# A change to a kernel

A Trainium2 kernel in raw Bass. Each change is traced through the code before it is run; then its result is given, and at the end why.

## The inputs

From the reference program:

~~~python
D_MODEL = 1024
BATCH = 1
SEQ = 1024
DEPTH = 1
MEM_LEN = 256
D_MIX = D_MODEL
SB_HEAD_DIM = 64
SB_WIDTH = D_MIX // 2
SB_HEADS = SB_WIDTH // SB_HEAD_DIM
POOL_WIDTH = D_MIX - SB_WIDTH
POOL_WINDOWS = (2, 4, 8, 16)
POOL_GROUPS = len(POOL_WINDOWS)
POOL_GROUP_DIM = POOL_WIDTH // POOL_GROUPS
IN_COLS = 3 * SB_WIDTH + POOL_WIDTH
Q_BLOCK = 128
MEM_HEADS = 4
MEM_HEAD_DIM = D_MODEL // MEM_HEADS
D_FF = 256 * ((8 * D_MODEL // 3 + 255) // 256)
FFN_RESIDUAL_WEIGHT = 0.5
EPS = 1e-6
kernel_name = "hybrid_stickbreaking_pool_macaron_layer"
_drawn_inputs = setup_inputs
def setup_inputs(seed: int = 0) -> dict:
    key = jax.random.key(seed)
    ks = jax.random.split(key, 24)
    def dense(k, shape, fan_in):
        return jax.random.normal(k, shape, jnp.float32) * fan_in ** -0.5
    def gain(k, shape):
        return 1.0 + 0.02 * jax.random.normal(k, shape, jnp.float32)
    L, D = DEPTH, D_MODEL
    return {
        "x": jax.random.normal(ks[0], (BATCH, SEQ, D), jnp.float32),
        "mem": jax.random.normal(ks[1], (BATCH, MEM_LEN, D), jnp.float32),
        "ffn1_norm": gain(ks[2], (L, D)),
        "ffn1_w_gate": dense(ks[3], (L, D, D_FF), D),
        "ffn1_w_up": dense(ks[4], (L, D, D_FF), D),
        "ffn1_w_down": dense(ks[5], (L, D_FF, D), D_FF),
        "mix_norm": gain(ks[6], (L, D)),
        "w_in": dense(ks[7], (L, D, IN_COLS), D),
        "w_pool": dense(ks[8], (L, POOL_GROUPS, POOL_GROUP_DIM, POOL_GROUP_DIM), POOL_GROUP_DIM),
        "pool_scale": gain(ks[9], (L, POOL_WIDTH)),
        "w_out": dense(ks[10], (L, D_MIX, D), D_MIX),
        "mem_q_norm": gain(ks[11], (L, D)),
        "mem_kv_norm": gain(ks[12], (L, D)),
        "mem_w_q": dense(ks[13], (L, D, D), D),
        "mem_w_kv": dense(ks[14], (L, D, 2 * D), D),
        "mem_w_o": dense(ks[15], (L, D, D), D),
        "ffn2_norm": gain(ks[16], (L, D)),
        "ffn2_w_gate": dense(ks[17], (L, D, D_FF), D),
        "ffn2_w_up": dense(ks[18], (L, D, D_FF), D),
        "ffn2_w_down": dense(ks[19], (L, D_FF, D), D_FF),
        "final_norm": gain(ks[20], (D,)),
    }
def setup_inputs(seed=0):
    import zlib
    import numpy as np
    out = dict(_drawn_inputs(seed))
    spreads = {}
    factors = {'ffn1_norm': 6.43,
     'mix_norm': 4.202,
     'pool_scale': 5.936,
     'mem_q_norm': 8.0,
     'mem_kv_norm': 8.0,
     'ffn2_norm': 22.798,
     'final_norm': 8.691}
    for name, (base, spread) in spreads.items():
        noise = np.random.default_rng([zlib.crc32(name.encode()), seed]).standard_normal(out[name].shape)
        drawn = base * np.exp(spread * noise) if base else spread * noise
        out[name] = __import__('jax').numpy.asarray(drawn.astype(out[name].dtype))
    for name, factor in factors.items():
        out[name] = (out[name] * factor).astype(out[name].dtype)
    return out
~~~

## The kernel

This version passes the check below. Parts that the changes do not touch are left out, as marked.

~~~python
from contextlib import ExitStack
import concourse.bass as bass
from concourse import mybir
ALU = mybir.AluOpType
ACT = mybir.ActivationFunctionType
F32 = mybir.dt.float32
F32R = mybir.dt.float32r
AX_X = mybir.AxisListType.X
P = 128
HALF = 512
EPS = 1e-6
POOL_WINDOWS = (2, 4, 8, 16)
PAD = max(POOL_WINDOWS)
def layer_program(nc, x, mem, ffn1_norm, ffn1_w_gate, ffn1_w_up, ffn1_w_down, mix_norm, w_in, w_pool,
                  pool_scale, w_out, mem_q_norm, mem_kv_norm, mem_w_q, mem_w_kv, mem_w_o,
                  ffn2_norm, ffn2_w_gate, ffn2_w_up, ffn2_w_down, final_norm, out):
    _, SEQ, D = x.shape
    MEM = mem.shape[1]
    F = ffn1_w_gate.shape[2]
    DC = D // P
    TC = SEQ // P
    HT = HALF // P
    FC = F // P
    GROUPS = FC // 2
    MC = MEM // P
    SBW = D // 2
    HEADS = SBW // 64
    SB_SCALE = 64 ** -0.5
    MHEADS = 4
    HD = D // MHEADS // P
    MEM_SCALE = (D // MHEADS) ** -0.5
    NG = len(POOL_WINDOWS)
    assert D == 1024 and SEQ == 2 * HALF and GROUPS % 2 == 1 and MC == 2
    ctx = ExitStack()
    with ctx:
        def sb(name, shape, dt=F32, into=ctx):
            return into.enter_context(nc.sbuf_tensor(name, shape, dt))
        def sem(name):
            return ctx.enter_context(nc.semaphore(name))
        def shared(name, kib, *sets):
            made = {}
            for tensors in sets:
                with ExitStack() as scope:
                    for n, shape, dt in tensors:
                        made[n] = sb(n, shape, dt, scope)
            sb(name, [P, kib * 256], F32)
            return made
        xT = sb("xT", [P, DC, SEQ])
        act_hi = sb("act_hi", [P, DC, SEQ], F32R)
        act_lo = sb("act_lo", [P, DC, SEQ], F32R)
        ident = sb("ident", [P, P])
# ... lines 52 to 95 left out
                    [("mq_hi", [P, DC, HALF], F32R), ("mq_lo", [P, DC, HALF], F32R)])
        r3 = shared("region3", 16,
                    [("pooled", [P, NG, SEQ], F32)],
                    [("mk_hi", [P, DC, MEM], F32R), ("mk_lo", [P, DC, MEM], F32R)])
        r4 = shared("region4", 36,
                    [("u", [P, PAD + SEQ], F32), ("s0", [P, PAD + SEQ], F32), ("s1", [P, PAD + SEQ], F32),
                     ("pool_hi", [P, 2, HALF], F32R), ("pool_lo", [P, 2, HALF], F32R),
                     ("wp_raw", [P, NG, P], F32), ("wp_hi", [P, NG, P], F32R), ("wp_lo", [P, NG, P], F32R),
                     ("stage_hi", [P, 2, HALF], F32R), ("stage_lo", [P, 2, HALF], F32R),
                     ("head_mean", [P, PAD], F32)],
                    [("beta", [P, 2, SEQ], F32), ("rest", [P, 2, SEQ], F32),
                     ("aT_hi", [P, TC, 2 * P], F32R), ("aT_lo", [P, TC, 2 * P], F32R)],
                    [("mv_hi", [P, MC, D], F32R), ("mv_lo", [P, MC, D], F32R),
                     ("prob", [P, 2, HT, MEM], F32),
                     ("pT_hi", [P, MC, HALF], F32R), ("pT_lo", [P, MC, HALF], F32R)])
# ... lines 111 to 113 left out
        v_hi, v_lo = r2["v_hi"], r2["v_lo"]
# ... lines 115 to 119 left out
        pool_hi, pool_lo = r4["pool_hi"], r4["pool_lo"]
        wp_raw, wp_hi, wp_lo = r4["wp_raw"], r4["wp_hi"], r4["wp_lo"]
        stage_hi, stage_lo = r4["stage_hi"], r4["stage_lo"]
        beta, rest, aT_hi, aT_lo = r4["beta"], r4["rest"], r4["aT_hi"], r4["aT_lo"]
        mv_hi, mv_lo, prob, pT_hi, pT_lo = r4["mv_hi"], r4["mv_lo"], r4["prob"], r4["pT_hi"], r4["pT_lo"]
        mstat = sb("mstat", [P, 2, 4, HT])
        mvar = sb("mvar", [P, 8, MC])
        fstat = sb("fstat", [P, 8, TC])
        q_spill_hi = nc.dram_tensor("q_spill_hi", [SBW, SEQ], F32).ap()
        q_spill_lo = nc.dram_tensor("q_spill_lo", [SBW, SEQ], F32).ap()
        k_spill_hi = nc.dram_tensor("k_spill_hi", [SBW, SEQ], F32).ap()
        k_spill_lo = nc.dram_tensor("k_spill_lo", [SBW, SEQ], F32).ap()
        ps = ctx.enter_context(nc.psum_tensor("ps", [P, 8, HALF], F32))
# ... lines 133 to 156 left out
        BANKS = 4
        LAST = 2 * DC * (GROUPS - 1)
# ... lines 159 to 164 left out
        s_pl_hi, s_pl = sem("s_pl_hi"), sem("s_pl")
        s_spill = [sem("s_spill0"), sem("s_spill1")]
        s_stack = [sem("s_stack0"), sem("s_stack1")]
        s_z, s_sig, s_mask, s_scan, s_a = sem("s_z"), sem("s_sig"), sem("s_mask"), sem("s_scan"), sem("s_a")
        s_aT_ps, s_aT_hi, s_aT = sem("s_aT_ps"), sem("s_aT_hi"), sem("s_aT")
        s_o, s_o_hi, s_o_free = sem("s_o"), sem("s_o_hi"), sem("s_o_free")
        b_in = [sem("b_in0"), sem("b_in1")]
# ... lines 172 to 183 left out
        def tok(half):
            return slice(half * HALF, (half + 1) * HALF)
        def cols(w, n):
            return w[:, n * P:(n + 1) * P].rearrange("(c p) m -> p c m", p=P)
        def plain(ap):
            return ap.bitcast(F32)
        wi = w_in[0]
        A_TILES = ([("u", g, cols(wi, 3 * SBW // P + g)) for g in range(NG)]
# ... lines 192 to 195 left out
        for n, (kind, j, _) in enumerate(A_TILES):
# ... lines 197 to 201 left out
        A_PROJ, A_U = len(A_UNITS), 2 * NG
        A_UNITS += [(None, "pool", g, half) for g in range(NG) for half in range(2)]
        mk_w, mv_w = mem_w_kv[0][:, 0:D], mem_w_kv[0][:, D:2 * D]
        B_TILES = [(kind, j, cols(w, j)) for kind, w in (
# ... lines 206 to 208 left out
        def tiles(kind, lo, hi):
            return [("tile", B0[kind] + j) for j in range(lo, hi)]
        def xn_steps(q, lo, hi):
            return [("xn", q, c) for c in range(lo, hi)]
        B_STEPS = tiles("out", 0, 1) + [("mem_rms",)] + tiles("out", 1, 3) + [("memT",)] + tiles("out", 3, DC)
# ... lines 214 to 216 left out
        B_STEPS += xn_steps(5, 0, 2) + tiles("mk", 6, 7) + xn_steps(5, 2, 4) + tiles("mk", 7, 8)
        B_STEPS += xn_steps(5, 4, 8) + tiles("mv", 0, DC) + tiles("q0", 0, DC)
        for h in range(MHEADS):
            B_STEPS += [("S", 0, h)] + tiles("q1", HD * h, HD * (h + 1)) + [("PV", 0, h)]
        for h in range(MHEADS):
            B_STEPS += [("S", 1, h)] + tiles("o0", HD * h, HD * (h + 1)) + [("PV", 1, h)]
        B_STEPS += tiles("o1", 0, 1) + [("tot", 6)] + tiles("o1", 1, 2) + [("bc", 6)]
        for j in range(2, DC - 2):
            B_STEPS += xn_steps(6, 2 * j - 4, 2 * j - 2) + tiles("o1", j, j + 1)
        B_STEPS += tiles("o1", DC - 2, DC)
        b_first, b_hi_of, n_units, n_hi, b_through = {}, {}, 0, 0, [0] * len(B_TILES)
        for step in B_STEPS:
# ... lines 229 to 239 left out
        ADDS = ("out", "o0", "o1")
        def add_halves(kind):
            return (0, 1) if kind == "out" else (int(kind[1]),)
        def pv_step(w):
            return ("PV", w // MHEADS, w % MHEADS)
        def tail_steps(q):
            steps = []
            for k in range(2 * DC):
                steps.append(("add", k))
                if k == DC + 1:
                    steps.append(("tot", q))
                if k == DC + 3:
                    steps.append(("bc", q))
                if k >= DC + 4:
                    steps.append(("xn", q, k - DC - 4))
            return steps + [("xn", q, c) for c in (4, 5)] + [("tot", q + 1)] + [("xn", q, c) for c in (6, 7)]
        M = HEADS * TC
        W = M // 2
        block = ctx.enter_context(nc.Block())
        @block.sync
        def _(sp):
            for i, w in enumerate((ffn1_norm, mix_norm, mem_q_norm, mem_kv_norm, ffn2_norm)):
# ... lines 262 to 268 left out
                def gate_up(c, first=False):
                    if not first:
                        sp.wait_ge(F_.gate_lo, c)
                    sp.dma_start(gate_raw[:], F_.gate[:, bass.ds(c * P, P)]
                                 .rearrange("(c p) m -> p c m", p=P)).then_inc(F_.gate_in, 16)
                    if not first:
                        sp.wait_ge(F_.up_lo, c)
                    sp.dma_start(up_raw[:], F_.up[:, bass.ds(c * P, P)]
                                 .rearrange("(c p) m -> p c m", p=P)).then_inc(F_.up_in, 16)
                def down(c, first=False):
                    if not first:
                        sp.wait_ge(F_.down_lo, c)
                    sp.dma_start(down_raw[:], F_.down[bass.ds(c * P, P), :]).then_inc(F_.down_in, 16)
# ... lines 282 to 346 left out
        def _(pool):
            pool.memset(ident[:], 0.0).then_inc(s_const, 1)
            pool.wait_ge(s_const, 1)
            pool.affine_select(out=ident[:], in_=ident[:], compare_op=ALU.not_equal, fill=1.0, base=0,
                               pattern=[[-1, P]], channel_multiplier=1).then_inc(s_const, 1)
            pool.memset(ones[:], 1.0).then_inc(s_const, 1)
            for t in range(PAD):
                pool.memset(recip_count[:, t:t + 1], 1.0 / (t + 1)).then_inc(s_counts, 1)
            def sum_squares(q, c, nth=None):
                nth = DC * q + c if nth is None else nth
                pool.wait_ge(s_sq, nth + 1)
                if c == 0:
                    if q >= 2:
                        pool.wait_ge(s_tot, q - 1)
                    pool.tensor_copy(ssq[:, tok(q % 2)], sq[:, nth % 2]).then_inc(s_ssq, 1)
                else:
                    pool.wait_ge(s_ssq, nth)
                    pool.tensor_tensor(ssq[:, tok(q % 2)], ssq[:, tok(q % 2)], sq[:, nth % 2],
                                       ALU.add).then_inc(s_ssq, 1)
            for q in range(4):
                for c in range(DC):
                    sum_squares(q, c)
            pool.wait_ge(f1.out_done, 2 * DC * GROUPS)
            for buf in (u, s0, s1):
                pool.memset(buf[:, 0:PAD], 0.0).then_inc(s_pads, 1)
            pool.wait_ge(s_pads, 3)
            links = 0
            for g, w in enumerate(POOL_WINDOWS):
                pool.wait_ge(a_free, 2 * (g + 1))
                if g:
                    pool.wait_ge(s_pooled, g)
                src, step, k = u, 1, 0
                while step < w:
                    dst = (s0, s1)[k % 2]
                    ins = pool.tensor_tensor(dst[:, PAD:], src[:, PAD:], src[:, PAD - step:PAD + SEQ - step],
                                             ALU.add)
                    step, src, k = 2 * step, dst, k + 1
                    if step < w:
                        links += 1
                        ins.then_inc(s_pchain, 1)
                        pool.wait_ge(s_pchain, links)
                    else:
                        ins.then_inc(s_wsum, 1)
            for m in range(M):
                diagonal = slice((m % TC) * P, (m % TC + 1) * P)
                pool.wait_ge(s_sig, 2 * (m + 1))
                for buf, fill in ((rest, 1.0), (beta, 0.0)):
                    pool.affine_select(out=buf[:, m % 2, diagonal], in_=buf[:, m % 2, diagonal],
                                       compare_op=ALU.is_gt, fill=fill, base=0, pattern=[[-1, P]],
                                       channel_multiplier=1).then_inc(s_mask, 1)
            for c in range(DC):
                for q in (4, 5):
                    sum_squares(q, c, nth=DC * 4 + 2 * c + q - 4)
            for q in (6, 7):
                for c in range(DC):
                    sum_squares(q, c)
        @block.tensor
        def _(pe):
            def three(to, w_hi, w_lo, m_hi, m_lo, first, last):
                pe.matmul(to, w_lo, m_hi, start=first, stop=False)
                pe.matmul(to, w_hi, m_lo, start=False, stop=False)
                return pe.matmul(to, w_hi, m_hi, start=False, stop=last)
            def norm_tot(q):
                pe.wait_ge(s_ssq, DC * (q + 1) if q != 4 else DC * 6 - 1)
                half = q % 2
                for j in range(HT):
                    mm = pe.matmul(ps[:, half, 2 * j:2 * j + 2],
                                   ssq[:, half * HALF + j * P:half * HALF + (j + 1) * P],
                                   ones[:, 0:2], start=True, stop=True)
                mm.then_inc(s_tot, 1)
            def norm_bc(q):
                pe.wait_ge(s_diag, q + 1)
                pe.matmul(ps[:, 2 + q % 2, :], ones[:], diag[:], start=True, stop=True).then_inc(s_bc, 1)
# ... lines 420 to 451 left out
                def gate_up(c):
                    for which in range(2):
                        for half in range(2):
                            product(c, which, half)
# ... lines 456 to 482 left out
                def output(k):
                    half, d = divmod(k, DC)
                    pe.wait_ge(F_.out_free, LAST + k + 1)
                    for s, (whi, wlo) in enumerate(((gate_hi, gate_lo), (up_hi, up_lo))):
                        mm = three(ps[:, 4 + k % 4, :], whi[:, d, :], wlo[:, d, :],
                                   h_hi[:, s, tok(half)], h_lo[:, s, tok(half)], s == 0, s == 1)
                    mm.then_inc(F_.out_done, 1)
# ... lines 490 to 504 left out
            def y_turn(t):
                pe.wait_ge(f2.out_free, BANKS + LAST + DC * (t // HT + 1))
                if t >= 2:
                    pe.wait_ge(s_y, t - 1)
                for c in range(DC):
                    mm = pe.transpose(ps[:, 2 * (t % 2) + c // 4, (c % 4) * P:(c % 4 + 1) * P],
                                      xT[:, c, t * P:(t + 1) * P], ident[:])
                mm.then_inc(s_yT, 1)
# ... lines 513 to 535 left out
                three(ps[:, 4 + k % 4, :], wp_hi[:, g, :], wp_lo[:, g, :],
                      pool_hi[:, half], pool_lo[:, half], True, True).then_inc(a_out, 1)
            def scores(m):
                h, i = divmod(m, TC)
                if i == 0:
                    pe.wait_ge(s_stack[h % 2], 96 * (h // 2 + 1))
                if m >= 2:
                    pe.wait_ge(s_sig, 2 * (m - 1))
                n = (i + 1) * P
                for lo in range(0, n, HALF):
                    keys = slice(lo, min(n, lo + HALF))
                    z = ps[:, 2 * (m % 2) + lo // HALF, 0:keys.stop - lo]
                    pe.matmul(z, q_stack[:, h % 2, i * P:(i + 1) * P], k_lo2[:, h % 2, keys],
                              start=True, stop=False)
                    mm = pe.matmul(z, q_stack[:, h % 2, i * P:(i + 1) * P], k_hi2[:, h % 2, keys],
                                   start=False, stop=True)
                mm.then_inc(s_z, 1)
            def turn(m):
                pe.wait_ge(s_a, m + 1)
                if m >= 1:
                    pe.wait_ge(s_aT, m)
                for j in range(m % TC + 1):
                    mm = pe.transpose(ps[:, 4 + j // 4, (j % 4) * P:(j % 4 + 1) * P],
                                      beta[:, m % 2, j * P:(j + 1) * P], ident[:])
                mm.then_inc(s_aT_ps, 1)
            def values(w):
                h, b = divmod(w, TC // 2)
                pe.wait_ge(s_aT, 2 * w + 2)
                if w >= 2:
                    pe.wait_ge(s_o_free, w - 1)
                pair = slice((h // 2) * P, (h // 2 + 1) * P)
                for j in range(2 * b + 2):
                    lo = P if j == 2 * b + 1 else 0
                    mm = three(ps[:, 6 + w % 2, lo:2 * P], v_hi[:, j, pair], v_lo[:, j, pair],
                               aT_hi[:, j, lo:2 * P], aT_lo[:, j, lo:2 * P], j == 0, j == 2 * b + 1)
                mm.then_inc(s_o, 1)
            pe.wait_ge(a_free, len(A_UNITS))
            for s in range(M + 4):
                if s < M:
                    scores(s)
                if 0 <= s - 2 < M:
                    turn(s - 2)
                if s >= 4 and s % 2 == 0 and (s - 4) // 2 < W:
                    values((s - 4) // 2)
            pe.wait_ge(s_o_free, W)
            for step in B_STEPS:
                k = b_first[step]
# ... lines 583 to 641 left out
                                       mq_hi[:, c, tt], mq_lo[:, c, tt], mk_hi[:, c, :], mk_lo[:, c, :],
                                       e == 0, e == HD - 1)
                    mm.then_inc(s_S, 1)
                elif step[0] == "PV":
                    _, half, h = step
                    w = half * MHEADS + h
                    pe.wait_ge(s_prob, w + 1)
# ... lines 649 to 652 left out
                            mm = pe.transpose(ps[:, 2 + m, t * P:(t + 1) * P],
                                              prob[:, w % 2, t, m * P:(m + 1) * P], ident[:])
                    mm.then_inc(s_pT_ps, 1)
                    pe.wait_ge(s_pT, w + 1)
                    for e in range(HD):
                        pe.wait_ge(b_free, k - 3)
                        ch = slice((HD * h + e) * P, (HD * h + e + 1) * P)
# ... lines 660 to 667 left out
        def _(act):
            def copy(to, src, scale=1.0):
                return act.activation(to, src, ACT.Copy, scale=scale)
            def square(q, c, nth=None):
                nth = DC * q + c if nth is None else nth
                if nth >= 2:
                    act.wait_ge(s_ssq, nth - 1)
                act.activation(sq[:, nth % 2], xT[:, c, tok(q % 2)], ACT.Square).then_inc(s_sq, 1)
            def norm_std(q):
                act.wait_ge(s_var, q + 1)
                act.activation(std[:, q, :], var[:, q, :], ACT.Sqrt).then_inc(s_std, 1)
            def xn_hi(q, c):
                act.wait_ge(s_xn_tmp, DC * q + c + 1)
                copy(act_hi[:, c, tok(q % 2)], xn_tmp[:, c % 2]).then_inc(s_xn_hi, 1)
            def first_weights(F_):
                act.wait_ge(F_.gate_in, 16)
                copy(gate_hi[:], gate_raw[:]).then_inc(F_.gate_hi, 1)
                act.wait_ge(F_.up_in, 16)
                copy(up_hi[:], up_raw[:]).then_inc(F_.up_hi, 1)
# ... lines 687 to 733 left out
            def a_weight(n):
                act.wait_ge(a_in[n % 2], 16 * (n // 2 + 1))
                if n >= 2:
                    act.wait_ge(a_out, a_through[n - 2])
                copy(wa_hi[:, n % 2], wa_raw[:, n % 2]).then_inc(a_hi, 1)
            def pool_hi_part(k):
                g, half = divmod(k, 2)
                act.wait_ge(s_pooled, g + 1)
                if k >= 2:
                    act.wait_ge(a_out, A_PROJ + k - 1)
                copy(pool_hi[:, half], pooled[:, g, tok(half)]).then_inc(s_pl_hi, 1)
# ... lines 745 to 773 left out
            def b_weight(n):
                act.wait_ge(b_in[n % 2], 16 * (n // 2 + 1))
                if n >= 2:
                    act.wait_ge(b_out, b_through[n - 2])
                copy(wb_hi[:, n % 2], wb_raw[:, n % 2]).then_inc(b_hi, 1)
            for s in range(M + 4):
                if s < M:
                    n = (s % TC + 1) * P
                    act.wait_ge(s_z, s + 1)
                    if s >= 2:
                        act.wait_ge(s_aT_ps, s - 1)
                    z = ps[:, 2 * (s % 2):2 * (s % 2) + 2, :].rearrange("p b n -> p (b n)")[:, 0:n]
                    act.activation(beta[:, s % 2, 0:n], z, ACT.Sigmoid, scale=SB_SCALE).then_inc(s_sig, 1)
                    act.activation(rest[:, s % 2, 0:n], z, ACT.Sigmoid, scale=-SB_SCALE).then_inc(s_sig, 1)
                m = s - 2
                if 0 <= m < M:
                    i = m % TC
                    act.wait_ge(s_aT_ps, m + 1)
                    if i % 2 == 0 and m >= 2:
                        act.wait_ge(s_o, m // 2)
                    aT = ps[:, 4:6, :].rearrange("p b (j t) -> p (b j) t", t=P)[:, 0:i + 1, :]
                    copy(aT_hi[:, 0:i + 1, (i % 2) * P:(i % 2 + 1) * P], aT).then_inc(s_aT_hi, 1)
                if s == M + 1:
                    b_weight(0)
                    b_weight(1)
                if s >= 4 and s % 2 == 0 and (s - 4) // 2 < W:
                    w = (s - 4) // 2
                    h, b = divmod(w, TC // 2)
                    rows = slice(64 * (h % 2), 64 * (h % 2 + 1))
                    act.wait_ge(s_o, w + 1)
                    copy(act_hi[rows, h // 2, b * 2 * P:(b + 1) * 2 * P],
                         ps[rows, 6 + w % 2, 0:2 * P]).then_inc(s_o_hi, 1)
            ahead = 2
            for step in B_STEPS:
                k = b_first[step]
# ... lines 809 to 848 left out
                elif step[0] == "S":
                    w = step[1] * MHEADS + step[2]
                    act.wait_ge(s_nmx, w + 1)
                    for t in range(HT):
                        act.activation(prob[:, w % 2, t, :], ps[:, t // 2, (t % 2) * MEM:(t % 2 + 1) * MEM],
                                       ACT.Exp, scale=MEM_SCALE, bias=mstat[:, w % 2, 1, t:t + 1],
                                       accum_out=mstat[:, w % 2, 2, t:t + 1]).then_inc(s_exp, 1)
                elif step[0] == "PV":
                    _, half, h = step
                    w = half * MHEADS + h
                    act.wait_ge(s_pT_ps, w + 1)
                    if w >= 1:
                        act.wait_ge(b_out, b_first[pv_step(w - 1)] + HD)
                    copy(pT_hi[:].rearrange("p m t -> p (m t)"),
                         ps[:, 2:4, :].rearrange("p m t -> p (m t)")).then_inc(s_pT_hi, 1)
                    for e in range(HD):
                        act.wait_ge(b_out, k + e + 1)
                        copy(act_hi[:, HD * h + e, tok(half)], ps[:, 4 + (k + e) % 4, :]).then_inc(b_ehi, 1)
            first_weights(f2)
            for c in range(DC):
# ... lines 869 to 881 left out
        def _(dve):
            def lo(to, value, hi):
                return dve.tensor_tensor(to, value, plain(hi), ALU.subtract)
            def newton(ms, root, cols_, chain, base):
                r, t, t2, y = cols_
                dve.reciprocal(r, root).then_inc(chain, 1)
                dve.wait_ge(chain, base + 1)
                dve.tensor_tensor(t, r, r, ALU.mult).then_inc(chain, 1)
                dve.wait_ge(chain, base + 2)
                dve.tensor_tensor(t2, t, ms, ALU.mult).then_inc(chain, 1)
                dve.wait_ge(chain, base + 3)
                dve.tensor_scalar(t, t2, -0.5, 1.5, ALU.mult, ALU.add).then_inc(chain, 1)
                dve.wait_ge(chain, base + 4)
                dve.tensor_tensor(y, r, t, ALU.mult).then_inc(chain, 1)
                dve.wait_ge(chain, base + 5)
            def norm_var(q):
                dve.wait_ge(s_tot, q + 1)
                dve.tensor_scalar(var[:, q, :], ps[:, q % 2, 0:2 * HT:2], 1.0 / D, EPS,
                                  ALU.mult, ALU.add).then_inc(s_var, 1)
            def norm_diag(q):
                dve.wait_ge(s_std, q + 1)
                newton(var[:, q, :], std[:, q, :], [rstd[:, q, i, :] for i in range(4)], s_chain, 5 * q)
                if q:
                    dve.wait_ge(s_bc, q)
                for j in range(HT):
                    ins = dve.tensor_scalar(diag[:, j * P:(j + 1) * P], ident[:], rstd[:, q, 3, j:j + 1], None,
                                            ALU.mult)
                ins.then_inc(s_diag, 1)
            def xn_lo(q, c):
                dve.wait_ge(s_xn_hi, DC * q + c + 1)
                lo(act_lo[:, c, tok(q % 2)], xn_tmp[:, c % 2], act_hi[:, c, tok(q % 2)]).then_inc(s_xn, 1)
# ... lines 913 to 925 left out
            def first_weights(F_):
                dve.wait_ge(F_.gate_hi, 1)
                lo(gate_lo[:], gate_raw[:], gate_hi[:]).then_inc(F_.gate_lo, 1)
                dve.wait_ge(F_.up_hi, 1)
                lo(up_lo[:], up_raw[:], up_hi[:]).then_inc(F_.up_lo, 1)
            def add(F_, before, k):
                half, d = divmod(k, DC)
                dve.wait_ge(F_.out_done, before + k + 1)
                dve.scalar_tensor_tensor(out=xT[:, d, tok(half)], in0=ps[:, 4 + k % 4, :], scalar=0.5,
                                         in1=xT[:, d, tok(half)], op0=ALU.mult,
                                         op1=ALU.add).then_inc(F_.out_free, 1)
# ... lines 937 to 1005 left out
            def a_weight(n):
                dve.wait_ge(a_hi, n + 1)
                lo(wa_lo[:, n % 2], wa_raw[:, n % 2], wa_hi[:, n % 2]).then_inc(a_lo, 1)
            def pool_lo_part(k):
                g, half = divmod(k, 2)
                dve.wait_ge(s_pl_hi, k + 1)
                lo(pool_lo[:, half], pooled[:, g, tok(half)], pool_hi[:, half]).then_inc(s_pl, 1)
# ... lines 1013 to 1063 left out
            def b_weight(n):
                dve.wait_ge(b_hi, n + 1)
                lo(wb_lo[:, n % 2], wb_raw[:, n % 2], wb_hi[:, n % 2]).then_inc(b_lo, 1)
            for s in range(M + 4):
                if s < M:
                    n = (s % TC + 1) * P
                    r = rest[:, s % 2, 0:n]
                    dve.wait_ge(s_mask, 2 * (s + 1))
                    dve.tensor_tensor_scan(r[:, ::-1], r[:, ::-1], r[:, ::-1], 1.0, ALU.mult,
                                           ALU.bypass).then_inc(s_scan, 1)
                    dve.wait_ge(s_scan, s + 1)
                    dve.tensor_tensor(beta[:, s % 2, 0:n - 1], beta[:, s % 2, 0:n - 1], rest[:, s % 2, 1:n],
                                      ALU.mult).then_inc(s_a, 1)
                m = s - 2
                if 0 <= m < M:
                    i = m % TC
                    aT = ps[:, 4:6, :].rearrange("p b (j t) -> p (b j) t", t=P)[:, 0:i + 1, :]
                    to = (slice(None), slice(0, i + 1), slice((i % 2) * P, (i % 2 + 1) * P))
                    dve.wait_ge(s_aT_hi, m + 1)
                    lo(aT_lo[to], aT, aT_hi[to]).then_inc(s_aT, 1)
                if s == M + 1:
                    b_weight(0)
                    b_weight(1)
                if s >= 4 and s % 2 == 0 and (s - 4) // 2 < W:
                    w = (s - 4) // 2
                    h, b = divmod(w, TC // 2)
                    at = (slice(64 * (h % 2), 64 * (h % 2 + 1)), h // 2, slice(b * 2 * P, (b + 1) * 2 * P))
                    dve.wait_ge(s_o_hi, w + 1)
                    lo(act_lo[at], ps[at[0], 6 + w % 2, 0:2 * P], act_hi[at]).then_inc(s_o_free, 1)
            ahead = 2
            for step in B_STEPS:
                k = b_first[step]
# ... lines 1096 to 1146 left out
                elif step[0] == "S":
# ... lines 1148 to 1150 left out
                    dve.tensor_reduce(st[:, 0, :], ps[:, 0:2, :].rearrange("p b (t m) -> p (b t) m", m=MEM),
                                      AX_X, ALU.max).then_inc(s_mx, 1)
                    dve.wait_ge(s_mx, w + 1)
                    dve.tensor_scalar(st[:, 1, :], st[:, 0, :], -MEM_SCALE, None, ALU.mult).then_inc(s_nmx, 1)
                elif step[0] == "PV":
                    _, half, h = step
                    w = half * MHEADS + h
                    st = mstat[:, w % 2]
                    dve.wait_ge(s_exp, HT * (w + 1))
                    dve.reciprocal(st[:, 3, :], st[:, 2, :]).then_inc(s_rinv, 1)
                    dve.wait_ge(s_rinv, w + 1)
                    for t in range(HT):
                        ins = dve.tensor_scalar(prob[:, w % 2, t, :], prob[:, w % 2, t, :], st[:, 3, t:t + 1], None,
                                                ALU.mult)
                    ins.then_inc(s_prob, 1)
                    dve.wait_ge(s_pT_hi, w + 1)
                    lo(pT_lo[:].rearrange("p m t -> p (m t)"), ps[:, 2:4, :].rearrange("p m t -> p (m t)"),
                       pT_hi[:].rearrange("p m t -> p (m t)")).then_inc(s_pT, 1)
                    for e in range(HD):
                        dve.wait_ge(b_ehi, b_hi_of[k + e] + 1)
                        lo(act_lo[:, HD * h + e, tok(half)], ps[:, 4 + (k + e) % 4, :],
                           act_hi[:, HD * h + e, tok(half)]).then_inc(b_free, 1)
# ... lines 1173 to 1185 left out
_INS = ["x", "mem", "ffn1_norm", "ffn1_w_gate", "ffn1_w_up", "ffn1_w_down", "mix_norm", "w_in", "w_pool",
        "pool_scale", "w_out", "mem_q_norm", "mem_kv_norm", "mem_w_q", "mem_w_kv", "mem_w_o",
        "ffn2_norm", "ffn2_w_gate", "ffn2_w_up", "ffn2_w_down", "final_norm"]
def kernel(**inputs):
# ... lines 1190 to 1194 left out
    for name in _INS:
        a = np.ascontiguousarray(inputs[name])
        arrays[f"in_{name}"] = a
        args.append(nc.dram_tensor(f"in_{name}", a.shape, mybir.dt.from_np(a.dtype), kind="ExternalInput").ap())
    shape = arrays["in_x"].shape
    args.append(nc.dram_tensor("out_y", shape, F32, kind="ExternalOutput").ap())
# ... lines 1201 to 1204 left out
~~~

## The check

Each version is built for the chip and then run in the instruction-level simulator with its race detector on. The run must end, and the outputs must be finite and agree with the reference within bounds. A version can fail by a data race, a semaphore race, a deadlock, NaN or inf, wrong values, a read of memory that it has not written, or a refusal by the build. The simulator fills memory that was never written with NaN and refuses most reads of bytes that still belong to an earlier tile. The race detector takes semaphore waits and drains, with what follows from them, as order. Queue order serves between TensorE's matmuls and transposes, except in the row-tile case below; on another engine it does not order a compute instruction's write after an earlier compute instruction's read, whatever the distance. It also counts as data races, when nothing orders them, two engines on one PSUM bank and 32-partition quadrant, reads included; two matmuls from different row tiles of one tiling mode into one bank and quadrant; and two Pool instructions in which different Q7 cores both read or both write the same 16 partitions, the cores being counted from each operand's start partition. A wait on an engine's compute instruction covers its earlier compute instructions. Most reads of SBUF or PSUM bytes last written under another tensor's name are refused, padding included.

## Change 1, to the kernel above

~~~diff
--- before.py
+++ after.py
@@ -30,6 +30,9 @@
     HD = D // MHEADS // P
     MEM_SCALE = (D // MHEADS) ** -0.5
     NG = len(POOL_WINDOWS)
+    PAIR_ORDER = (0, 3, 1, 2)
+    AT_BLOCKS = 12
+    AT_FIRST = {0: 8, 3: 0, 1: 8, 2: 0}
     assert D == 1024 and SEQ == 2 * HALF and GROUPS % 2 == 1 and MC == 2
     ctx = ExitStack()
     with ctx:
@@ -96,6 +99,7 @@
                     [("mq_hi", [P, DC, HALF], F32R), ("mq_lo", [P, DC, HALF], F32R)])
         r3 = shared("region3", 16,
                     [("pooled", [P, NG, SEQ], F32)],
+                    [("beta", [P, 4, SEQ], F32)],
                     [("mk_hi", [P, DC, MEM], F32R), ("mk_lo", [P, DC, MEM], F32R)])
         r4 = shared("region4", 36,
                     [("u", [P, PAD + SEQ], F32), ("s0", [P, PAD + SEQ], F32), ("s1", [P, PAD + SEQ], F32),
@@ -103,8 +107,8 @@
                      ("wp_raw", [P, NG, P], F32), ("wp_hi", [P, NG, P], F32R), ("wp_lo", [P, NG, P], F32R),
                      ("stage_hi", [P, 2, HALF], F32R), ("stage_lo", [P, 2, HALF], F32R),
                      ("head_mean", [P, PAD], F32)],
-                    [("beta", [P, 2, SEQ], F32), ("rest", [P, 2, SEQ], F32),
-                     ("aT_hi", [P, TC, 2 * P], F32R), ("aT_lo", [P, TC, 2 * P], F32R)],
+                    [("rest", [P, 3, SEQ], F32),
+                     ("aT_hi", [P, AT_BLOCKS, 2 * P], F32R), ("aT_lo", [P, AT_BLOCKS, 2 * P], F32R)],
                     [("mv_hi", [P, MC, D], F32R), ("mv_lo", [P, MC, D], F32R),
                      ("prob", [P, 2, HT, MEM], F32),
                      ("pT_hi", [P, MC, HALF], F32R), ("pT_lo", [P, MC, HALF], F32R)])
@@ -120,7 +124,7 @@
         pool_hi, pool_lo = r4["pool_hi"], r4["pool_lo"]
         wp_raw, wp_hi, wp_lo = r4["wp_raw"], r4["wp_hi"], r4["wp_lo"]
         stage_hi, stage_lo = r4["stage_hi"], r4["stage_lo"]
-        beta, rest, aT_hi, aT_lo = r4["beta"], r4["rest"], r4["aT_hi"], r4["aT_lo"]
+        beta, rest, aT_hi, aT_lo = r3["beta"], r4["rest"], r4["aT_hi"], r4["aT_lo"]
         mv_hi, mv_lo, prob, pT_hi, pT_lo = r4["mv_hi"], r4["mv_lo"], r4["prob"], r4["pT_hi"], r4["pT_lo"]
         mstat = sb("mstat", [P, 2, 4, HT])
         mvar = sb("mvar", [P, 8, MC])
@@ -165,7 +169,8 @@
         s_pl_hi, s_pl = sem("s_pl_hi"), sem("s_pl")
         s_spill = [sem("s_spill0"), sem("s_spill1")]
         s_stack = [sem("s_stack0"), sem("s_stack1")]
-        s_z, s_sig, s_mask, s_scan, s_a = sem("s_z"), sem("s_sig"), sem("s_mask"), sem("s_scan"), sem("s_a")
+        s_z, s_sig, s_mask, s_scan = sem("s_z"), sem("s_sig"), sem("s_mask"), sem("s_scan")
+        s_a, s_a_far = sem("s_a"), sem("s_a_far")
         s_aT_ps, s_aT_hi, s_aT = sem("s_aT_ps"), sem("s_aT_hi"), sem("s_aT")
         s_o, s_o_hi, s_o_free = sem("s_o"), sem("s_o_hi"), sem("s_o_free")
         b_in = [sem("b_in0"), sem("b_in1")]
@@ -217,9 +222,11 @@
         B_STEPS += xn_steps(5, 0, 2) + tiles("mk", 6, 7) + xn_steps(5, 2, 4) + tiles("mk", 7, 8)
         B_STEPS += xn_steps(5, 4, 8) + tiles("mv", 0, DC) + tiles("q0", 0, DC)
         for h in range(MHEADS):
-            B_STEPS += [("S", 0, h)] + tiles("q1", HD * h, HD * (h + 1)) + [("PV", 0, h)]
+            B_STEPS += [("S", 0, h)] + tiles("q1", HD * h, HD * h + 1) + [("T", 0, h)]
+            B_STEPS += tiles("q1", HD * h + 1, HD * (h + 1)) + [("PV", 0, h)]
         for h in range(MHEADS):
-            B_STEPS += [("S", 1, h)] + tiles("o0", HD * h, HD * (h + 1)) + [("PV", 1, h)]
+            B_STEPS += [("S", 1, h)] + tiles("o0", HD * h, HD * h + 1) + [("T", 1, h)]
+            B_STEPS += tiles("o0", HD * h + 1, HD * (h + 1)) + [("PV", 1, h)]
         B_STEPS += tiles("o1", 0, 1) + [("tot", 6)] + tiles("o1", 1, 2) + [("bc", 6)]
         for j in range(2, DC - 2):
             B_STEPS += xn_steps(6, 2 * j - 4, 2 * j - 2) + tiles("o1", j, j + 1)
@@ -255,6 +262,31 @@
             return steps + [("xn", q, c) for c in (4, 5)] + [("tot", q + 1)] + [("xn", q, c) for c in (6, 7)]
         M = HEADS * TC
         W = M // 2
+        turns_before = [0]
+        for m in range(M):
+            i = 2 * PAIR_ORDER[m % TC // 2] + m % 2
+            turns_before.append(turns_before[-1] + i // 4 + 1)
+        def tile_at(m):
+            return m // TC, 2 * PAIR_ORDER[m % TC // 2] + m % 2
+        def pair_at(w):
+            return w // (TC // 2), PAIR_ORDER[w % (TC // 2)]
+        z_bank, z_free_after, holds = [], [], {}
+        for m in range(M):
+            i, first = tile_at(m)[1], (z_bank[-1][1] % 4 if m else 0)
+            z_bank.append((first, first + i // 4 + 1))
+            z_free_after.append(max([holds.get(b, -1) + 1 for b in range(*z_bank[m])]))
+            holds.update((b, m) for b in range(*z_bank[m]))
+        assert all(end <= 4 for _, end in z_bank)
+        def weighed(m):
+            return sum(tile_at(k)[1] >= 4 for k in range(m + 1))
+        def turns(m):
+            i = tile_at(m)[1]
+            return [(turns_before[m] + n, 4 + (turns_before[m] + n) % 3, 4 * n, min(4 * n + 4, i + 1))
+                    for n in range(i // 4 + 1)]
+        def aT_part(buf, m, lo_, hi_):
+            first = AT_FIRST[tile_at(m)[1] // 2]
+            return buf[:, first + lo_:first + hi_, (m % 2) * P:(m % 2 + 1) * P]
+        STICK_LAG, TURN_LAG, VALUE_LAG = 1, 3, 6
         block = ctx.enter_context(nc.Block())
         @block.sync
         def _(sp):
@@ -387,13 +419,25 @@
                         pool.wait_ge(s_pchain, links)
                     else:
                         ins.then_inc(s_wsum, 1)
-            for m in range(M):
-                diagonal = slice((m % TC) * P, (m % TC + 1) * P)
-                pool.wait_ge(s_sig, 2 * (m + 1))
-                for buf, fill in ((rest, 1.0), (beta, 0.0)):
-                    pool.affine_select(out=buf[:, m % 2, diagonal], in_=buf[:, m % 2, diagonal],
+            def mask(m):
+                i = tile_at(m)[1]
+                for nth, (buf, slot, fill) in enumerate(((rest, m % 3, 1.0), (beta, m % 4, 0.0))):
+                    diagonal = buf[:, slot, i * P:(i + 1) * P]
+                    pool.wait_ge(s_sig, 2 * m + nth + 1)
+                    pool.affine_select(out=diagonal, in_=diagonal,
                                        compare_op=ALU.is_gt, fill=fill, base=0, pattern=[[-1, P]],
                                        channel_multiplier=1).then_inc(s_mask, 1)
+            def weigh(m):
+                n = min((tile_at(m)[1] + 1) * P, HALF + 1)
+                pool.wait_ge(s_mask, 2 * (m + 1))
+                pool.wait_ge(s_scan, m + 1)
+                pool.tensor_tensor(beta[:, m % 4, 0:n - 1], beta[:, m % 4, 0:n - 1], rest[:, m % 3, 1:n],
+                                   ALU.mult).then_inc(s_a, 1)
+            for s in range(M + 1):
+                if s < M:
+                    mask(s)
+                if s >= 1:
+                    weigh(s - 1)
             for c in range(DC):
                 for q in (4, 5):
                     sum_squares(q, c, nth=DC * 4 + 2 * c + q - 4)
@@ -536,15 +580,15 @@
                 three(ps[:, 4 + k % 4, :], wp_hi[:, g, :], wp_lo[:, g, :],
                       pool_hi[:, half], pool_lo[:, half], True, True).then_inc(a_out, 1)
             def scores(m):
-                h, i = divmod(m, TC)
-                if i == 0:
+                h, i = tile_at(m)
+                if m % TC == 0:
                     pe.wait_ge(s_stack[h % 2], 96 * (h // 2 + 1))
-                if m >= 2:
-                    pe.wait_ge(s_sig, 2 * (m - 1))
+                if z_free_after[m]:
+                    pe.wait_ge(s_sig, 2 * z_free_after[m])
                 n = (i + 1) * P
                 for lo in range(0, n, HALF):
                     keys = slice(lo, min(n, lo + HALF))
-                    z = ps[:, 2 * (m % 2) + lo // HALF, 0:keys.stop - lo]
+                    z = ps[:, z_bank[m][0] + lo // HALF, 0:keys.stop - lo]
                     pe.matmul(z, q_stack[:, h % 2, i * P:(i + 1) * P], k_lo2[:, h % 2, keys],
                               start=True, stop=False)
                     mm = pe.matmul(z, q_stack[:, h % 2, i * P:(i + 1) * P], k_hi2[:, h % 2, keys],
@@ -552,31 +596,36 @@
                 mm.then_inc(s_z, 1)
             def turn(m):
                 pe.wait_ge(s_a, m + 1)
-                if m >= 1:
-                    pe.wait_ge(s_aT, m)
-                for j in range(m % TC + 1):
-                    mm = pe.transpose(ps[:, 4 + j // 4, (j % 4) * P:(j % 4 + 1) * P],
-                                      beta[:, m % 2, j * P:(j + 1) * P], ident[:])
-                mm.then_inc(s_aT_ps, 1)
+                if weighed(m):
+                    pe.wait_ge(s_a_far, weighed(m))
+                for nth, bank, first, end in turns(m):
+                    if nth >= 3:
+                        pe.wait_ge(s_aT, nth - 2)
+                    for j in range(first, end):
+                        mm = pe.transpose(ps[:, bank, (j - first) * P:(j - first + 1) * P],
+                                          beta[:, m % 4, j * P:(j + 1) * P], ident[:])
+                    mm.then_inc(s_aT_ps, 1)
             def values(w):
-                h, b = divmod(w, TC // 2)
-                pe.wait_ge(s_aT, 2 * w + 2)
-                if w >= 2:
-                    pe.wait_ge(s_o_free, w - 1)
+                h, b = pair_at(w)
+                pe.wait_ge(s_aT, turns_before[2 * w + 2])
+                if w:
+                    pe.wait_ge(s_o_free, w)
                 pair = slice((h // 2) * P, (h // 2 + 1) * P)
+                o = ps[:, 7, (w % 2) * 2 * P:(w % 2 + 1) * 2 * P]
                 for j in range(2 * b + 2):
                     lo = P if j == 2 * b + 1 else 0
-                    mm = three(ps[:, 6 + w % 2, lo:2 * P], v_hi[:, j, pair], v_lo[:, j, pair],
-                               aT_hi[:, j, lo:2 * P], aT_lo[:, j, lo:2 * P], j == 0, j == 2 * b + 1)
+                    block = AT_FIRST[b] + j
+                    mm = three(o[:, lo:], v_hi[:, j, pair], v_lo[:, j, pair],
+                               aT_hi[:, block, lo:], aT_lo[:, block, lo:], j == 0, j == 2 * b + 1)
                 mm.then_inc(s_o, 1)
             pe.wait_ge(a_free, len(A_UNITS))
-            for s in range(M + 4):
+            for s in range(M + VALUE_LAG):
                 if s < M:
                     scores(s)
-                if 0 <= s - 2 < M:
-                    turn(s - 2)
-                if s >= 4 and s % 2 == 0 and (s - 4) // 2 < W:
-                    values((s - 4) // 2)
+                if 0 <= s - TURN_LAG < M:
+                    turn(s - TURN_LAG)
+                if s >= VALUE_LAG and (s - VALUE_LAG) % 2 == 0:
+                    values((s - VALUE_LAG) // 2)
             pe.wait_ge(s_o_free, W)
             for step in B_STEPS:
                 k = b_first[step]
@@ -642,7 +691,7 @@
                                        mq_hi[:, c, tt], mq_lo[:, c, tt], mk_hi[:, c, :], mk_lo[:, c, :],
                                        e == 0, e == HD - 1)
                     mm.then_inc(s_S, 1)
-                elif step[0] == "PV":
+                elif step[0] == "T":
                     _, half, h = step
                     w = half * MHEADS + h
                     pe.wait_ge(s_prob, w + 1)
@@ -653,6 +702,9 @@
                             mm = pe.transpose(ps[:, 2 + m, t * P:(t + 1) * P],
                                               prob[:, w % 2, t, m * P:(m + 1) * P], ident[:])
                     mm.then_inc(s_pT_ps, 1)
+                elif step[0] == "PV":
+                    _, half, h = step
+                    w = half * MHEADS + h
                     pe.wait_ge(s_pT, w + 1)
                     for e in range(HD):
                         pe.wait_ge(b_free, k - 3)
@@ -776,33 +828,38 @@
                 if n >= 2:
                     act.wait_ge(b_out, b_through[n - 2])
                 copy(wb_hi[:, n % 2], wb_raw[:, n % 2]).then_inc(b_hi, 1)
-            for s in range(M + 4):
+            for s in range(M + VALUE_LAG):
                 if s < M:
-                    n = (s % TC + 1) * P
+                    n = (tile_at(s)[1] + 1) * P
                     act.wait_ge(s_z, s + 1)
-                    if s >= 2:
-                        act.wait_ge(s_aT_ps, s - 1)
-                    z = ps[:, 2 * (s % 2):2 * (s % 2) + 2, :].rearrange("p b n -> p (b n)")[:, 0:n]
-                    act.activation(beta[:, s % 2, 0:n], z, ACT.Sigmoid, scale=SB_SCALE).then_inc(s_sig, 1)
-                    act.activation(rest[:, s % 2, 0:n], z, ACT.Sigmoid, scale=-SB_SCALE).then_inc(s_sig, 1)
-                m = s - 2
+                    z = ps[:, slice(*z_bank[s]), :].rearrange("p b n -> p (b n)")[:, 0:n]
+                    if s >= 3:
+                        act.wait_ge(s_a, s - 2)
+                        if weighed(s - 3):
+                            act.wait_ge(s_a_far, weighed(s - 3))
+                    act.activation(rest[:, s % 3, 0:n], z, ACT.Sigmoid, scale=-SB_SCALE).then_inc(s_sig, 1)
+                    if s >= 4:
+                        act.wait_ge(s_aT_ps, turns_before[s - 3])
+                    act.activation(beta[:, s % 4, 0:n], z, ACT.Sigmoid, scale=SB_SCALE).then_inc(s_sig, 1)
+                m = s - TURN_LAG
                 if 0 <= m < M:
-                    i = m % TC
-                    act.wait_ge(s_aT_ps, m + 1)
-                    if i % 2 == 0 and m >= 2:
-                        act.wait_ge(s_o, m // 2)
-                    aT = ps[:, 4:6, :].rearrange("p b (j t) -> p (b j) t", t=P)[:, 0:i + 1, :]
-                    copy(aT_hi[:, 0:i + 1, (i % 2) * P:(i % 2 + 1) * P], aT).then_inc(s_aT_hi, 1)
-                if s == M + 1:
+                    for nth, bank, first, end in turns(m):
+                        act.wait_ge(s_aT_ps, nth + 1)
+                        if m % 2 == 0 and first == 0 and m >= 4:
+                            act.wait_ge(s_o, m // 2 - 1)
+                        copy(aT_part(aT_hi, m, first, end),
+                             ps[:, bank, 0:(end - first) * P].rearrange("p (j t) -> p j t", t=P)
+                             ).then_inc(s_aT_hi, 1)
+                if s == M + 2:
                     b_weight(0)
                     b_weight(1)
-                if s >= 4 and s % 2 == 0 and (s - 4) // 2 < W:
-                    w = (s - 4) // 2
-                    h, b = divmod(w, TC // 2)
+                if s >= VALUE_LAG and (s - VALUE_LAG) % 2 == 0:
+                    w = (s - VALUE_LAG) // 2
+                    h, b = pair_at(w)
                     rows = slice(64 * (h % 2), 64 * (h % 2 + 1))
                     act.wait_ge(s_o, w + 1)
                     copy(act_hi[rows, h // 2, b * 2 * P:(b + 1) * 2 * P],
-                         ps[rows, 6 + w % 2, 0:2 * P]).then_inc(s_o_hi, 1)
+                         ps[rows, 7, (w % 2) * 2 * P:(w % 2 + 1) * 2 * P]).then_inc(s_o_hi, 1)
             ahead = 2
             for step in B_STEPS:
                 k = b_first[step]
@@ -853,7 +910,7 @@
                         act.activation(prob[:, w % 2, t, :], ps[:, t // 2, (t % 2) * MEM:(t % 2 + 1) * MEM],
                                        ACT.Exp, scale=MEM_SCALE, bias=mstat[:, w % 2, 1, t:t + 1],
                                        accum_out=mstat[:, w % 2, 2, t:t + 1]).then_inc(s_exp, 1)
-                elif step[0] == "PV":
+                elif step[0] == "T":
                     _, half, h = step
                     w = half * MHEADS + h
                     act.wait_ge(s_pT_ps, w + 1)
@@ -861,6 +918,8 @@
                         act.wait_ge(b_out, b_first[pv_step(w - 1)] + HD)
                     copy(pT_hi[:].rearrange("p m t -> p (m t)"),
                          ps[:, 2:4, :].rearrange("p m t -> p (m t)")).then_inc(s_pT_hi, 1)
+                elif step[0] == "PV":
+                    _, half, h = step
                     for e in range(HD):
                         act.wait_ge(b_out, k + e + 1)
                         copy(act_hi[:, HD * h + e, tok(half)], ps[:, 4 + (k + e) % 4, :]).then_inc(b_ehi, 1)
@@ -1064,32 +1123,36 @@
             def b_weight(n):
                 dve.wait_ge(b_hi, n + 1)
                 lo(wb_lo[:, n % 2], wb_raw[:, n % 2], wb_hi[:, n % 2]).then_inc(b_lo, 1)
-            for s in range(M + 4):
-                if s < M:
-                    n = (s % TC + 1) * P
-                    r = rest[:, s % 2, 0:n]
-                    dve.wait_ge(s_mask, 2 * (s + 1))
-                    dve.tensor_tensor_scan(r[:, ::-1], r[:, ::-1], r[:, ::-1], 1.0, ALU.mult,
-                                           ALU.bypass).then_inc(s_scan, 1)
-                    dve.wait_ge(s_scan, s + 1)
-                    dve.tensor_tensor(beta[:, s % 2, 0:n - 1], beta[:, s % 2, 0:n - 1], rest[:, s % 2, 1:n],
-                                      ALU.mult).then_inc(s_a, 1)
-                m = s - 2
+            def stick(m):
+                n = (tile_at(m)[1] + 1) * P
+                r = rest[:, m % 3, 0:n]
+                dve.wait_ge(s_mask, 2 * (m + 1))
+                dve.tensor_tensor_scan(r[:, ::-1], r[:, ::-1], r[:, ::-1], 1.0, ALU.mult,
+                                       ALU.bypass).then_inc(s_scan, 1)
+                if n > HALF:
+                    dve.wait_ge(s_scan, m + 1)
+                    dve.tensor_tensor(beta[:, m % 4, HALF:n - 1], beta[:, m % 4, HALF:n - 1],
+                                      rest[:, m % 3, HALF + 1:n], ALU.mult).then_inc(s_a_far, 1)
+            for s in range(M + VALUE_LAG):
+                if 0 <= s - STICK_LAG < M:
+                    stick(s - STICK_LAG)
+                m = s - TURN_LAG
                 if 0 <= m < M:
-                    i = m % TC
-                    aT = ps[:, 4:6, :].rearrange("p b (j t) -> p (b j) t", t=P)[:, 0:i + 1, :]
-                    to = (slice(None), slice(0, i + 1), slice((i % 2) * P, (i % 2 + 1) * P))
-                    dve.wait_ge(s_aT_hi, m + 1)
-                    lo(aT_lo[to], aT, aT_hi[to]).then_inc(s_aT, 1)
-                if s == M + 1:
+                    for nth, bank, first, end in turns(m):
+                        dve.wait_ge(s_aT_hi, nth + 1)
+                        lo(aT_part(aT_lo, m, first, end),
+                           ps[:, bank, 0:(end - first) * P].rearrange("p (j t) -> p j t", t=P),
+                           aT_part(aT_hi, m, first, end)).then_inc(s_aT, 1)
+                if s == M + 2:
                     b_weight(0)
                     b_weight(1)
-                if s >= 4 and s % 2 == 0 and (s - 4) // 2 < W:
-                    w = (s - 4) // 2
-                    h, b = divmod(w, TC // 2)
+                if s >= VALUE_LAG and (s - VALUE_LAG) % 2 == 0:
+                    w = (s - VALUE_LAG) // 2
+                    h, b = pair_at(w)
                     at = (slice(64 * (h % 2), 64 * (h % 2 + 1)), h // 2, slice(b * 2 * P, (b + 1) * 2 * P))
                     dve.wait_ge(s_o_hi, w + 1)
-                    lo(act_lo[at], ps[at[0], 6 + w % 2, 0:2 * P], act_hi[at]).then_inc(s_o_free, 1)
+                    lo(act_lo[at], ps[at[0], 7, (w % 2) * 2 * P:(w % 2 + 1) * 2 * P],
+                       act_hi[at]).then_inc(s_o_free, 1)
             ahead = 2
             for step in B_STEPS:
                 k = b_first[step]
@@ -1152,10 +1215,6 @@
                                       AX_X, ALU.max).then_inc(s_mx, 1)
                     dve.wait_ge(s_mx, w + 1)
                     dve.tensor_scalar(st[:, 1, :], st[:, 0, :], -MEM_SCALE, None, ALU.mult).then_inc(s_nmx, 1)
-                elif step[0] == "PV":
-                    _, half, h = step
-                    w = half * MHEADS + h
-                    st = mstat[:, w % 2]
                     dve.wait_ge(s_exp, HT * (w + 1))
                     dve.reciprocal(st[:, 3, :], st[:, 2, :]).then_inc(s_rinv, 1)
                     dve.wait_ge(s_rinv, w + 1)
@@ -1163,9 +1222,14 @@
                         ins = dve.tensor_scalar(prob[:, w % 2, t, :], prob[:, w % 2, t, :], st[:, 3, t:t + 1], None,
                                                 ALU.mult)
                     ins.then_inc(s_prob, 1)
+                elif step[0] == "T":
+                    _, half, h = step
+                    w = half * MHEADS + h
                     dve.wait_ge(s_pT_hi, w + 1)
                     lo(pT_lo[:].rearrange("p m t -> p (m t)"), ps[:, 2:4, :].rearrange("p m t -> p (m t)"),
                        pT_hi[:].rearrange("p m t -> p (m t)")).then_inc(s_pT, 1)
+                elif step[0] == "PV":
+                    _, half, h = step
                     for e in range(HD):
                         dve.wait_ge(b_ehi, b_hi_of[k + e] + 1)
                         lo(act_lo[:, HD * h + e, tok(half)], ps[:, 4 + (k + e) % 4, :],
~~~

### Trace

1. The hunks, in order.
- Constants: `PAIR_ORDER`, `AT_BLOCKS`, `AT_FIRST`.
- region3 gains `beta [P, 4, SEQ]`. region4's second set becomes `rest` with 3 slots and `aT_hi`/`aT_lo` with 12 blocks. `beta` is rebound to `r3`.
- New semaphore `s_a_far`.
- `B_STEPS`: a `T` step after the first tile following each `S`.
- Helpers `turns_before`, `tile_at`, `pair_at`, `z_bank`, `z_free_after`, `weighed`, `turns`, `aT_part`, and the lags 1, 3, 6.
- Pool: `mask` plus `weigh`, the near multiply, incrementing `s_a`.
- PE: `scores` on banks 0-3, `turn` on banks 4-6, `values` on the two halves of bank 7; transposes of `prob` move to `T`.
- ACT: sigmoid order swapped, new waits, copies per turn, `b_weight` at M+2, `T`/`PV` split.
- DVE: `stick`, `lo` per turn, softmax normalisation moved into `S`, `T`/`PV` split.

2. Space. region3 `beta` is 4·1024·4 = 16384 B against 16 KiB. region4 is 3·4096 = 12288 for `rest`, 12·256·4 = 12288 for each of `aT_hi` and `aT_lo`, 36864 in all, exactly 36·1024. Both regions keep their size, so nothing outside them moves.

3. Is region3 still in use when beta is first written? `pooled` is read by ACT in `pool_hi_part` and by DVE in `pool_lo_part`. DVE's `s_pl` feeds the pool products, and PE runs `pe.wait_ge(a_free, len(A_UNITS))` with the pool units included. ACT's first beta write follows `act.wait_ge(s_z, s + 1)`, so it is behind both reads. At the other end, `mk_hi`/`mk_lo` are results of B units, and PE starts those only after `pe.wait_ge(s_o_free, W)`, past the last transposes of beta.

4. Region4's overlap also moved. The first set lays out `stage_hi` at 26816-30912, `stage_lo` at 30912-35008, `head_mean` to 35072. The old `aT_lo` ended at 32768; the new one spans 24576-36864, so pair 0 (blocks 8, 9) now writes within 32768-34816 at m=0 and m=1, over the end of `stage_lo` slot 0 and over slot 1. Is its spill DMA finished? The sync lines are left out. The old code wrote `stage_hi` slot 1 (28864-30912) within head 0, and the only printed DMA-related gate before it was `s_stack[0]` at m=0. That gate must therefore already cover slot-1 spills of `stage_hi`; `stage_lo` in the same slot is presumably counted with them, though this cannot be read. `head_mean` is consumed before `s_pooled`, well upstream of the first `s_z`.

5. z banks. Tile order i = 0,1,6,7,2,3,4,5 takes 1,1,2,2,1,1,2,2 banks: (0,1), (1,2), (2,4), (0,2), (2,3), (3,4), (0,2), (2,4), then (0,1) again. `z_free_after` is 0,0,0,2,3,3,4,6, then 7,7,8,10. m=3 takes banks 0 and 1 from tiles 0 and 1 and waits `s_sig` 4, which is both sigmoids of both tiles. m=7 takes banks 2 and 3 from tiles 4 and 5 and waits 12. ACT reads exactly `slice(*z_bank[s])`. No bank has PE and ACT together.

6. `rest` and `beta` slots. ACT at s writes `rest[s%3]` after `s_a` ≥ s-2 (weigh s-3) and `s_a_far` ≥ `weighed(s-3)`; weigh itself waited for the scan. It writes `beta[s%4]` after `s_aT_ps` ≥ `turns_before[s-3]`, the turns of tiles 0 to s-4. At s=4: tile 0 transposed, value 1. At s=10: `turns_before[7]` = 1+1+2+2+1+1+2 = 10, tiles 0-6. The previous owner of each slot is retired.

7. Mask order. ACT now increments `s_sig` first for rest, then beta; Pool waits 2m+1 for rest and 2m+2 for beta. These match. `weigh(m)` waits `s_mask` 2(m+1) and `s_scan` m+1, so neither same-engine nor cross-engine dependencies lean on queue order. Pool operands are SBUF at partition 0, each core on its own partitions, a legal `tensor_tensor`.

8. Do the two multiplies partition the columns? i=7: n=1024; Pool takes beta 0..511 with rest 1..512; DVE takes beta 512..1022 with rest 513..1023. i=4: DVE 512..638. i=3: n=512, Pool 0..510, no DVE. `weighed` counts i ≥ 4, agreeing with `n > HALF`. Column n-1 is zeroed by the strict mask. Disjoint writes, and `rest` is only read by both.

9. Turns. nth uses bank 4+nth%3 and waits `s_aT` ≥ nth-2, meaning DVE finished turn nth-3, and DVE had waited for ACT's copy of it. i=6 gives blocks 0-3 and 4-6 in two turns. ACT on turn nth and DVE on turn nth-1 are in different banks.

10. aT blocks. Pairs 0,3,1,2 occupy 8-9, 0-7, 8-11, 0-5, so neighbours in time are disjoint and pair v reuses v-2's space. ACT waits `s_o` ≥ m//2-1 at the even tile's first turn, values v-2 complete: m=4 waits 1, m=62 waits 30. DVE's `aT_lo` write follows through `s_aT_hi`. `values` reads only block 2b+1 from column P, which the odd tile wrote; slot `m % 2` equals i % 2 in every pair.

11. Bank 7 holds two output halves. Could start=True of w+1 clear bits of w, or PE collide with a reader? `if w: pe.wait_ge(s_o_free, w)` holds PE until DVE has read w-1, and DVE read after ACT. The Trainium skill's PSUM page says a starting matmul clears bits over the whole bank, harmless to a finished group.

12. Progress. At s: ACT's sigmoids need weigh s-3 (Pool trip s-2, after mask s-2) and turn s-4 (PE trip s-1). PE's turn s-3 needs weigh s-3 and lo of earlier turns, at latest DVE trip s-1. DVE's stick s-1 needs mask s-1. values w runs at 2w+6 and needs turns of 2w+1 from trip 2w+4. Every edge points to an earlier trip or earlier in the same trip. At the tail, ACT reaches `b_weight` at M+2 after copying tile M-1, before evacuating W-2. values(W-1) needs that evacuation, which now sits behind `b_in`. A stall would need the hidden sync code to gate `b_in` on the last `s_o`; that cannot be read. The last trip with values is s=M+4, inside range M+6.

13. T step. DVE in S writes `s_nmx`, then waits `s_exp` HT(w+1); ACT's S needs only `s_nmx`, so no cycle. `st` was used in S already, its setup in left-out lines. ACT's `pT_hi` write waits for PV of w-1 via `b_out`. prob slot w%2 is rewritten after ACT waited `s_pT_ps` in T of w-1. Banks 2-3 for pT are apart from S's 0-1 and the units' 4-7. `b_first[("T", ..)]` comes from left-out lines that key every step; a step without units should keep the current count.

14. Weighing. No fault shows in the printed lines. The riskiest new accesses are `aT_lo` over `stage_lo` slot 1, closed by the `s_stack` wait as inferred, and beta over `pooled`, closed by `pe.wait_ge(a_free, len(A_UNITS))`. The residual risk sits in the unseen sync waits, as a race or a tail stall. The forecast is a pass.

Verdict before the run: it passes the check (chance of passing: 80 in 100).

### Result

The version passed the check.

## Why change 1 passed

A near version failed with a data race:

~~~text
PsumBankConflict: PSUM bank conflict (core 0): PE WRITE(ps) and the earlier DVE READ(ps) both use PSUM bank 7, partitions 0-31, and nothing orders them: the earlier instruction is DVE instruction #550 and engine PE is only synchronized with DVE instructions through #549.
Prior Instruction I-10884 : DVE TensorTensor wait:S[s_o_hi]>=1 out=[dt.float32r@act_lo_set:[[8192, 64], [1, 256]]] in=[dt.float32@ps_set+3584:[[4096, 64], [1, 256]], dt.float32@act_hi_set:[[8192, 64], [1, 256]]] op=AluOpType.subtract  update:S[s_o_free]++1
[cut]
~~~

From that version to this one (the hunks that bear on the fault; 7 others are left out):

~~~diff
--- before.py
+++ after.py
@@ -607,6 +609,6 @@
                 h, b = pair_at(w)
                 pe.wait_ge(s_aT, turns_before[2 * w + 2])
-                if w >= 2:
-                    pe.wait_ge(s_o_free, w - 1)
+                if w:
+                    pe.wait_ge(s_o_free, w)
                 pair = slice((h // 2) * P, (h // 2 + 1) * P)
                 o = ps[:, 7, (w % 2) * 2 * P:(w % 2 + 1) * 2 * P]
~~~

The change moves both value outputs into bank 7: `o = ps[:, 7, (w % 2) * 2 * P:(w % 2 + 1) * 2 * P]`. Before, they alternated over banks 6 and 7, so a two-deep wait (`s_o_free` at `w - 1`) was enough, because consecutive groups touched different banks. Disjoint columns of one bank do not help. The check counts two engines on one PSUM bank and 32-partition quadrant as a race, and the Trainium skill's PSUM page gives the same rule for the chip, whether the bytes overlap or not.

The line that keeps it right is `if w: pe.wait_ge(s_o_free, w)`. `values(1)` waits for 1, which DVE posts after its `lo` on output 0. That `lo` waits for `s_o_hi`, so ACT's read is finished too.

The near version kept `if w >= 2: pe.wait_ge(s_o_free, w - 1)`, so `values(1)` had no such wait. Its message names DVE #550, with `wait:S[s_o_hi]>=1` and input `ps_set+3584`. Since 3584 is 7·512, this is the read of output 0 in bank 7. PE was synchronized only through #549. The writer's id is cut, but among the value outputs only `values(1)` fits: `values(2)` waits for `s_o_free` at 1, which covers this read. The 7 other hunks that differ are not printed.

The trace in hindsight. The forecast was right. Step 11 decided it: it asked whether PE could collide with a reader of bank 7 and closed that with the exact wait the near version lacks. Recounted and correct: the z banks and their waits 0,0,0,2,3,3,4,6,7,7,8,10; ten turns at s=10; `s_o` 30 at m=62; the last values trip s=M+4.

Step 4 inferred from an unprinted sync wait that the `stage_lo` spill is finished, and step 12 left the `b_in` gate at the tail open. Step 13 assumed the count in `b_first` for a step without units. The pass settles these three for the simulator only. Step 14 ranked the `stage_lo` and `pooled` overlaps as riskiest, though bank 7 is where the near version broke.

To carry over. When alternating PSUM outputs are moved from two banks into two halves of one bank, recount the writer's wait: it must cover the readers of the immediately preceding output, since collisions go by bank and quadrant, not by column.
